# A change to a kernel

A Trainium2 kernel in raw Bass. Each change is traced through the code before it is run; then its result is given, and at the end why.

## The inputs

From the reference program:

~~~python
D_MODEL = 1024
BATCH = 1
SEQ = 512
DEPTH = 1
N_BRANCH = 3
MIX_W = D_MODEL // 2
RWKV_HEAD = 64
RWKV_HEADS = MIX_W // RWKV_HEAD
RWKV_DECAY_RANK = 64
RWKV_A_RANK = 64
RWKV_G_RANK = 128
RWKV_GN_EPS = RWKV_HEAD * 1e-5
S5_GROUP = 16
S5_GROUPS = MIX_W // S5_GROUP
S5_STATE = 64
GLA_HEADS = 4
GLA_DV = MIX_W // GLA_HEADS
GLA_DK = GLA_DV // 2
GLA_GATE_RANK = 16
GLA_GATE_NORM = 16.0
GLA_CHUNK = 64
N_MEM = 256
XA_HEADS = 4
XA_HEAD = D_MODEL // XA_HEADS
D_FF = 2816
CONV_W = 3
NORM_EPS = 1e-6
RWKV_SIZES = (MIX_W, MIX_W, MIX_W, RWKV_DECAY_RANK, RWKV_A_RANK, RWKV_G_RANK)
RWKV_COLS = 3 * MIX_W + RWKV_DECAY_RANK + RWKV_A_RANK + RWKV_G_RANK
S5_COLS = MIX_W
GLA_SIZES = (GLA_HEADS * GLA_DK, GLA_HEADS * GLA_DK, MIX_W, GLA_GATE_RANK, MIX_W)
GLA_COLS = 2 * GLA_HEADS * GLA_DK + 2 * MIX_W + GLA_GATE_RANK
GATE_COLS = N_BRANCH * D_MODEL
IN_SIZES = (RWKV_COLS, S5_COLS, GLA_COLS, GATE_COLS)
N_IN = RWKV_COLS + S5_COLS + GLA_COLS + GATE_COLS
DEPTH_2 = 2
def setup_inputs(seed=0):
    out = dict(first_inputs(seed))
    for name, value in second_inputs(seed + 1).items():
        if name != "x":
            out[name + "_2"] = value
    return out
def setup_inputs(seed=0):
    import zlib
    import numpy as np
    out = dict(_drawn_inputs(seed))
    spreads = {}
    factors = {'rw_w_up': 3.807,
     'rw_a0': 4.933,
     'rw_k_k': 8.0,
     'rw_k_a': 8.0,
     'rw_ln_w': 8.0,
     'rw_ln_b': 8.0,
     's5_a_re': 64.0,
     's5_a_im': 40.856,
     's5_b_re': 58.808,
     's5_b_im': 57.624,
     's5_c_re': 58.96,
     's5_c_im': 57.256,
     's5_log_step': 42.312,
     's5_b_glu': 8.0,
     'gla_norm': 8.0,
     'norm_mem': 8.0,
     'norm_xattn': 8.0,
     'norm_ffn': 3.951,
     'ffn_conv_b': 3.916,
     'ctx_2': 4.053,
     'norm_mix_w_2': 3.673,
     'attn_q_norm_2': 8.0,
     'attn_k_norm_2': 8.0,
     'hgrn_out_norm_2': 6.91,
     'norm_ffn_w_2': 3.218}
    for name, (base, spread) in spreads.items():
        noise = np.random.default_rng([zlib.crc32(name.encode()), seed]).standard_normal(out[name].shape)
        drawn = base * np.exp(spread * noise) if base else spread * noise
        out[name] = __import__('jax').numpy.asarray(drawn.astype(out[name].dtype))
    for name, factor in factors.items():
        out[name] = (out[name] * factor).astype(out[name].dtype)
    return out
~~~

## The kernel

This version passes the check below. Parts that the changes do not touch are left out, as marked.

~~~python
import math
from contextlib import ExitStack, contextmanager
import numpy as np
import concourse.bass as bass
from concourse import mybir
from concourse.alu_op_type import AluOpType as ALU
F32 = mybir.dt.float32
F32R = mybir.dt.float32r
ACT = mybir.ActivationFunctionType
AX = mybir.AxisListType
P = 128
D = 1024
DT = D // P
L = 512
CTX = 256
T = CTX + L
HALF = T // 2
MEM = 256
LAT, CTX_ = slice(CTX, T), slice(0, CTX)
# ... lines 20 to 59 left out
        self.sem, self.base = sem, 0
    def at(self, k, i=None, per=0):
        return self.base + k if i is None else i * per + (self.base + k)
# ... lines 63 to 66 left out
        self.eng, self.sem, self.n, self.i, self.per = eng, count.sem, count.base, None, 0
    def tick(self):
        self.n += 1
        return 1
    def now(self):
        return self.n if self.i is None else self.i * self.per + self.n
# ... lines 73 to 84 left out
        self.counts, self.made = {}, {}
# ... lines 86 to 93 left out
        self.tiles = 0
    def sb(self, name, shape, ctx=None, dtype=F32):
        self.made[name] = self.made.get(name, 0) + 1
        if self.made[name] > 1:
            name += f"_{self.made[name]}"
        return (ctx or self.ctx).enter_context(self.nc.sbuf_tensor(name, shape, dtype))
    def count(self, name):
        if name not in self.counts:
            self.counts[name] = Count(self.ctx.enter_context(self.nc.semaphore(name)))
        return self.counts[name]
    def vec(self, name, t=0, w=1):
        return self.V[:, VCOL[name] + t:VCOL[name] + t + w]
    def const(self, name, a=0, w=None):
        w = dict(CONSTS)[name] if w is None else w
        return self.K[:, CCOL[name] + a:CCOL[name] + a + w]
    @contextmanager
    def stage(self):
        ends = {}
        with self.nc.Block() as block:
            yield block, ends
        for name, k in ends.items():
            self.count(name).base += k
    def engine(self, eng, name, ends):
        return Steps(eng, self.count(name))
# ... lines 118 to 126 left out
    k.V = k.sb("vectors", [P, NV])
    k.K = k.sb("constants", [P, NC_])
    k.X = k.sb("residual", [P, DT, T])
    k.ring = k.sb("ring", [P, 2, SLOT])
    k.MOD = k.sb("modulation", [P, ADA_TILES, 2])
    k.BANKS = k.ctx.enter_context(nc.psum_tensor("banks", [P, 8, 512], F32))
    k.PS = [k.BANKS[:, b, :] for b in range(8)]
# ... lines 134 to 138 left out
        c.base = 8
    k.dve_steps = k.count("vector_steps")
    k.act_steps = k.count("scalar_steps")
# ... lines 142 to 156 left out
        def _(sp):
            sp.dma_start(k.out, k.X[:, :, LAT]).then_inc(stored.sem, 16)
            sp.wait_ge(stored.sem, 16)
# ... lines 160 to 162 left out
        self.hi = k.sb(name + "_high", [P, tiles, width], ctx, F32R)
        self.lo = k.sb(name + "_low", [P, tiles, width], ctx, F32R)
    def at(self, t, cols, rows=slice(0, P)):
        c = slice(cols.start - self.first, cols.stop - self.first)
        return self.hi[rows, t, c], self.lo[rows, t, c]
# ... lines 168 to 183 left out
        before = sum(1 for x in lay.owner[:n % lay.per_slot + 1] if x == name) + (n // lay.per_slot) * len(mine)
        return lay.k.emptied[name].sem, self.value(lay.k.emptied[name].base, len(mine), before)
class Layer:
    def __init__(self, k, section, nslots, tiles, nparts, on, split=False):
        self.k, self.tiles, self.nparts, self.split = k, tiles, nparts, split
# ... lines 189 to 242 left out
    cols = wide // kt
    rounded, ready = k.count("weights_rounded"), k.count("weights_split")
# ... lines 245 to 266 left out
        def made(count, place, n=1):
            s, i, j = place
            return count.at(s * tiles + j + n) if i is None else count.at(s * tiles + j + n, i, lay.body * tiles)
        def low(e, place):
            s, i, j = place
            b = (s * tiles + j) % 2
            e.eng.wait_ge(rounded.sem, made(rounded, place))
            low_part(e, by_k(WL, b), weights((lay.g0 + s) % 2, j), by_k(WH, b))
            e.eng.wait_ge(e.sem, e.now())
            e.eng.sem_inc(ready.sem, 1)
        with k.stage() as (block, ends):
            @block.sync
            def _(sp):
                lay.load_ahead(sp, keep_free)
# ... lines 281 to 336 left out
def norm(k, src, n, cols, gain, dst, scale=None, shift=None, ones="ones", scalefree=False):
    squared, summed, rooted = (k.count(x) for x in ("squared", "squares_summed", "rooted"))
    a, b = cols
    w = b - a
    made, rounded = k.count("norm_made"), k.count("norm_rounded")
# ... lines 342 to 369 left out
            def _(pe):
                for t in range(n):
                    pe.wait_ge(squared.sem, squared.at(t + 1))
                    pe.matmul(k.PS[4][:, 0:w], k.const("ones"), sq[:, t % 2, 0:w],
                              start=(t == 0), stop=(t == n - 1)).then_inc(summed.sem, 1)
# ... lines 375 to 406 left out
    e.eng.activation(out, mean, ACT.Ln, scale=scale, bias=eps[0:out.shape[0], :]).then_inc(e.sem, e.tick())
    e.eng.wait_ge(e.sem, e.now())
    e.eng.activation(out, out, ACT.Exp, scale=-0.5).then_inc(e.sem, e.tick())
# ... lines 410 to 412 left out
    X = k.X
    k.H = H = Split(k, "normed", L, s, first=CTX)
# ... lines 415 to 426 left out
        def _(v):
            v.sem_inc(k.emptied["vector"].sem, 8)
            v.sem_inc(k.emptied["scalar"].sem, 8)
            for x, eps in k.eps.items():
                v.memset(eps[:], x)
# ... lines 432 to 462 left out
        def _(v):
            e = k.engine(v, "vector_steps", ends)
            for t in range(n):
                v.tensor_copy(k.X[:, t, CTX:T], src[:, t, :]).then_inc(e.sem, e.tick())
                v.wait_ge(e.sem, e.now())
            ends["vector_steps"] = n
# ... lines 469 to 474 left out
def at(buf, t, a=None, b=None):
    a = 0 if a is None else a
    b = buf.shape[2] if b is None else b
    if isinstance(t, int):
        return buf[:, t, a:b]
    return buf[:, bass.ds(t, 1), a:b].rearrange("p a n -> p (a n)")
# ... lines 481 to 515 left out
                def _(v):
                    e = k.engine(v, "vector_steps", ends)
                    v.tensor_scalar(OM[:], k.vec("mu", 0, 16), -1.0, 1.0, ALU.mult, ALU.add).then_inc(e.sem, e.tick())
                    v.wait_ge(e.sem, e.now())
                    ends["vector_steps"] = 1
# ... lines 521 to 537 left out
    squashed, made, taken = k.count("squashed"), k.count("products_ready"), k.count("operands_ready")
# ... lines 539 to 545 left out
            def _(sp):
                sp.dma_start(WS[:], k.dram["rw_up"]).then_inc(fetched.sem, 16)
                for n in range(2):
                    ada_load(k, sp, n)
            @block.gpsimd
            def _(g):
                e = k.engine(g, "gpsimd_steps", ends)
                g.memset(CW[:], 0.0).then_inc(e.sem, e.tick())
                g.wait_ge(e.sem, e.now())
                g.sem_inc(cleared.sem, 1)
                ends["gpsimd_steps"] = 1
# ... lines 557 to 636 left out
        EL, EX, EN, BI, V = (buf(x) for x in ("el", "ex", "en", "bi", "v"))
# ... lines 638 to 659 left out
            def _(sp):
                for n in range(2, ADA_GROUPS):
                    sp.wait_ge(ada_used.sem, ada_used.at(n))
                    ada_load(k, sp, n)
                sp.wait_ge(ada_used.sem, ada_used.at(ADA_GROUPS + 1))
                k.load_slot(sp, k.place["gates0"] + 1)
            @block.gpsimd
            def _(g):
                e = k.engine(g, "gpsimd_steps", ends)
                with e.loop(L // C, 1) as i:
                    g.wait_ge(ada_used.sem, ada_used.at(1, i, PER_A))
                    g.tensor_copy(CWC[:], CW[:, :, bass.ds(i * (2 * PER_A), ADA_ROWS + 2 * PER_A)]).then_inc(e.sem, e.tick())
                    g.wait_ge(e.sem, e.now())
                    g.sem_inc(windowed.sem, 1)
                ends["gpsimd_steps"] = e.n - k.pool_steps.base
# ... lines 675 to 844 left out
    operands, products, rooted = k.count("operands_ready"), k.count("products_ready"), k.count("rooted")
# ... lines 846 to 891 left out
            def _(a):
                e = k.engine(a, "scalar_steps", ends)
                for t in range(MT):
                    a.wait_ge(products.sem, products.at(SUMS.index((2, t)) + 1))
                    inverse_root(e, B[:, t % 2, 1, :], k.PS[4 * (t % 2) + 2][:], 1.0 / 64, k.eps[GN_EPS])
                    a.sem_inc(rooted.sem, 1)
                ends["scalar_steps"] = 2 * MT
# ... lines 899 to 902 left out
        def keep(e, t, part, ps, at_):
            e.eng.activation(at(U, t), ps[:], ACT.Copy).then_inc(e.sem, e.tick())
            e.eng.wait_ge(e.sem, e.now())
# ... lines 906 to 915 left out
            def _(v):
                e = k.engine(v, "vector_steps", ends)
                v.tensor_tensor(Y[:], Y[:], S[:], ALU.mult).then_inc(e.sem, e.tick())
                v.wait_ge(e.sem, e.now())
                ends["vector_steps"] = 1
# ... lines 921 to 940 left out
        def _(sp):
            sp.dma_start(SB[:], k.dram["s5b"]).then_inc(fetched.sem, 16)
            sp.dma_start(SC[:], k.dram["s5c"]).then_inc(fetched.sem, 16)
            sp.dma_start(IOTA[:], k.dram["iota"]).then_inc(fetched.sem, 16)
# ... lines 945 to 1007 left out
        ends.update(small_weights_loaded=48, squashed=2, operands_ready=1)
    angles, tables, driven = k.count("angles_ready"), k.count("tables_ready"), k.count("drive_used")
    forced, turned, summed = k.count("products_ready"), k.count("operands_ready"), k.count("exps_ready")
# ... lines 1011 to 1027 left out
            def turn(i):
                x, tau = ANG[:, i % 2], W["tau"][:, i:i + 1]
                a.activation(x[:, 0, :], IOTA[:], ACT.Copy, scale=tau).then_inc(e.sem, e.tick())
                a.activation(x[:, 1, :], IOTA[:], ACT.Identity, scale=tau, bias=k.eps[0.25][:]).then_inc(e.sem, e.tick())
                a.wait_ge(e.sem, e.now())
                a.sem_inc(turns.sem, 1)
# ... lines 1034 to 1111 left out
        ends.update(turns_ready=ST, angles_ready=ST, tables_ready=ST, drive_used=ST, products_ready=ST, operands_ready=ST,
                    exps_ready=ST, exps_used=MT)
# ... lines 1114 to 1118 left out
        def keep(e, t, part, ps, at_):
            e.eng.activation(at(PG, t), ps[:], ACT.Copy).then_inc(e.sem, e.tick())
            e.eng.wait_ge(e.sem, e.now())
# ... lines 1122 to 1126 left out
    fetched, made, out, back = (k.count(x) for x in ("small_weights_loaded", "products_ready", "squashed", "operands_ready"))
# ... lines 1128 to 1132 left out
            def _(sp):
                sp.dma_start(WG[:], k.dram["gk_up"]).then_inc(fetched.sem, 16)
            @block.tensor
            def _(pe):
                pe.wait_ge(fetched.sem, fetched.at(16))
                for t in range(2):
                    mm = pe.matmul(k.PS[t][:], WG[0:16, t * P:t * P + P], GKD[0:16, :])
                mm.then_inc(made.sem, 1)
# ... lines 1141 to 1177 left out
        V, EE = k.sb("glc_v", [P, 2, 4, C], s), k.sb("glc_end", [P, 2, 2, 1], s)
# ... lines 1179 to 1287 left out
    squared, summed, rooted = (k.count(x) for x in ("squared", "squares_summed", "rooted"))
# ... lines 1289 to 1305 left out
            def _(pe):
                pe.wait_ge(squared.sem, squared.at(1))
                for h in range(4):
                    pe.matmul(k.PS[h][:], k.const("ones"), SQ[:, h, :]).then_inc(summed.sem, 1)
            @block.vector
            def _(v):
                e = k.engine(v, "vector_steps", ends)
                v.wait_ge(rooted.sem, rooted.at(1))
                v.scalar_tensor_tensor(OT[:], OT[:], k.vec("gla_norm"), SQ[:], ALU.mult, ALU.mult).then_inc(e.sem, e.tick())
                v.wait_ge(e.sem, e.now())
                v.tensor_tensor(Y[:], OT[:], PG[:, 8:12, :], ALU.mult).then_inc(e.sem, e.tick())
                v.wait_ge(e.sem, e.now())
                ends["vector_steps"] = 2
            ends.update(squared=1, squares_summed=4, rooted=1)
def cross_attention(k):
    X = k.X
    loaded = k.count("inputs_loaded")
    with ExitStack() as s0:
        H = Split(k, "normed", L, s0, first=CTX)
        with ExitStack() as s:
            MN = k.sb("memory", [P, DT, MEM], s)
            KT = k.sb("xa_keys", [P, DT, MEM], s)
            VT = k.sb("xa_values", [P, MEM // P, D], s)
# ... lines 1329 to 1331 left out
                def _(sp):
                    sp.dma_start(MN[:], k.dram["mem"]).then_inc(loaded.sem, 16)
                    sp.wait_ge(loaded.sem, loaded.at(16))
# ... lines 1335 to 1358 left out
class Rows:
    def __init__(self, parts, partition_start=0):
        (self.hi, self.lo), self.partition_start = parts, partition_start
class Job:
    def __init__(self, q, k, keys, queries, v, out):
        self.q, self.k, self.keys, self.queries, self.v, self.out = q, k, keys, queries, v, out
def attention(k, jobs, scale):
    units = [(j, qt) for j, job in enumerate(jobs) for qt in range(job.queries // P)]
    last_of = {}
    for u, (j, qt) in enumerate(units):
        last_of[j] = u
    n_units = len(units)
# ... lines 1371 to 1376 left out
    scored, maxed, exped, normed, turned, kept_s, kept_v, made, taken = (k.count(x) for x in (
        "scores_ready", "maximum_ready", "exps_ready", "probs_ready", "probs_turned", "turned_kept_scalar",
        "turned_kept_vector", "products_ready", "products_taken"))
    with ExitStack() as s:
        PB = k.sb("at_probs", [P, 2, kmax], s)
        PT = k.sb("at_turned", [P, 2, kmax // P, qmax], s)
        OS = k.sb("at_out", [P, 2, qmax], s)
        parted = k.count("output_parted")
        MX, NM, SM, RS = (k.sb("at_" + x, [P, 2], s) for x in ("max", "bias", "sum", "inverse"))
        with k.stage() as (block, ends):
# ... lines 1387 to 1438 left out
            def _(v):
# ... lines 1440 to 1465 left out
                def normalise(u):
                    x = slice(u % 2, u % 2 + 1)
                    probs = PB[:, u % 2, 0:jobs[units[u][0]].keys]
# ... lines 1469 to 1472 left out
                def keep(u):
                    j, qt = units[u]
# ... lines 1475 to 1478 left out
                    v.tensor_copy(PT[:, j % 2, 1:2 * n:2, qt * P:qt * P + P],
                                  k.PS[5][:, 0:n * P].rearrange("p (c n) -> p c n", n=P)).then_inc(kept_v.sem, 1)
# ... lines 1481 to 1492 left out
            def _(g):
                e = k.engine(g, "gpsimd_steps", ends)
                for n, (j, o) in enumerate(outs):
# ... lines 1496 to 1499 left out
                    g.tensor_copy(r.hi, x).then_inc(e.sem, e.tick())
# ... lines 1501 to 1503 left out
                    g.sem_inc(parted.sem, 1)
                ends["gpsimd_steps"] = e.n - k.pool_steps.base
            @block.scalar
            def _(a):
                e = k.engine(a, "scalar_steps", ends)
                def exponentials(u):
                    job = jobs[units[u][0]]
                    b, x = 2 * (u % 2), slice(u % 2, u % 2 + 1)
                    a.wait_ge(maxed.sem, maxed.at(u + 1))
                    if u >= 2:
                        a.wait_ge(turned.sem, turned.at(u - 1))
                    sc = k.BANKS[:].rearrange("p b n -> p (b n)")[:, b * 512:b * 512 + job.keys]
                    a.activation(PB[:, u % 2, 0:job.keys], sc, ACT.Exp, scale=scale, bias=NM[:, x],
                                 accum_out=SM[:, x]).then_inc(e.sem, e.tick())
                    a.wait_ge(e.sem, e.now())
                    a.sem_inc(exped.sem, 1)
                def keep(u):
                    j, qt = units[u]
                    a.wait_ge(turned.sem, turned.at(u + 1))
                    if qt == 0 and j >= 2:
                        a.wait_ge(made.sem, made.at(first_out[j - 1]))
                    n = jobs[j].keys // P // 2
                    a.activation(PT[:, j % 2, 0:2 * n:2, qt * P:qt * P + P],
                                 k.PS[4][:, 0:n * P].rearrange("p (c n) -> p c n", n=P),
                                 ACT.Copy).then_inc(kept_s.sem, 1)
# ... lines 1529 to 1535 left out
            ends.update(output_parted=len(outs), scores_ready=n_units, maximum_ready=n_units, exps_ready=n_units, probs_ready=n_units,
                        probs_turned=n_units, turned_kept_scalar=n_units, turned_kept_vector=n_units,
                        products_ready=len(outs), products_taken=len(outs))
def conv_ffn(k):
    X = k.X
    squashed = k.count("squashed")
    with ExitStack() as s:
        U = Split(k, "ffn_hidden", L, s, first=CTX, tiles=FT)
        with ExitStack() as s1:
            H = Split(k, "normed", L, s1, first=CTX)
# ... lines 1546 to 1575 left out
def both_parts(e, U, t, x):
    hi, lo = at(U.hi, t), at(U.lo, t)
    e.eng.tensor_copy(hi, x).then_inc(e.sem, e.tick())
# ... lines 1579 to 1581 left out
def second_block(k):
    s = k.arena2
    X = k.X
    norm(k, lambda t: X[:, t, LAT], DT, (0, L), lambda t: k.vec("norm_final", t), lambda t: X[:, t, LAT])
    MOD = k.MOD
    GN = k.sb("scaled_gains", [P, 4, DT, 2], s)
    modulation(k, MOD, GN)
    def normed(dst, layer, which, with_ctx=True):
        for c, cols in ((1, LAT), (0, CTX_)):
# ... lines 1591 to 1603 left out
    def swiglu_latent(up, down, layer):
        with ExitStack() as s1:
            U = Split(k, "ffn_hidden", L, s1, first=CTX, tiles=FT)
            with ExitStack() as s2:
                H = Split(k, "normed", L, s2, first=CTX)
# ... lines 1609 to 1625 left out
    def swiglu(H, up, down, layer, parts):
        with ExitStack() as s1:
            U = k.sb("ffn_hidden", [P, FT, T], s1)
            def act(e, t, part, ps, at_):
                a, b = (CTX, T) if part == 0 else (0, CTX)
# ... lines 1631 to 1639 left out
            linear(k, up, [H.operand(LAT), H.operand(CTX_)][:parts], act,
                   on=["scalar", "scalar", "vector", "vector"])
            gated(down, lambda c: lambda kk: U[:, kk, c], layer, 1, parts, kt=FT, tiles=1)
    with ExitStack() as s1:
        H = Split(k, "normed", T, s1)
        normed(H.at, 0, 0)
        gqa(k, H, lambda: gated("wo2", H.operand, 0, 0, 2))
        if k.upto == 20:
            return debug_copy(k, X[:, :, LAT], DT)
        normed(H.at, 0, 1)
        swiglu(H, "ffn_up2", "ffn_down2", 0, 2)
    if k.upto == 21:
        return debug_copy(k, X[:, :, LAT], DT)
    with ExitStack() as s1:
        OH = k.sb("hgrn_out", [P, DT, L], s1)
        with ExitStack() as s2:
            k.H = k.sb("normed", [P, DT, T], s2)
            normed(lambda t, cols: k.H[:, t, cols], 1, 0)
# ... lines 1658 to 1662 left out
    norm(k, lambda t: X[:, t, LAT], DT, (0, L), lambda t: k.vec("final2", t), lambda t: X[:, t, LAT])
def modulation(k, MOD, GN):
    with k.stage() as (block, ends):
        @block.sync
        def _(sp):
            sp.wait_ge(k.count("context_loaded").sem, 16)
        @block.vector
        def _(v):
            e = k.engine(v, "vector_steps", ends)
            for layer in range(2):
                for which in range(2):
                    row = 48 * layer + 24 * which + 8
                    w = k.vec("nffn2" if which else "nmix2", 8 * layer, 8)
                    v.scalar_tensor_tensor(GN[:, 2 * layer + which], MOD[:, row:row + 8, :], 1.0,
                                           w.rearrange("p (t a) -> p t a", a=1).to_broadcast([P, DT, 2]),
                                           ALU.add, ALU.mult).then_inc(e.sem, e.tick())
            v.wait_ge(e.sem, e.now())
            ends["vector_steps"] = 4
# ... lines 1681 to 1688 stand in the diff
                a, b = (CTX, T) if part == 0 else (0, CTX)
                e.eng.activation(at(buf, t, a, b), ps[:, 0:b - a], ACT.Copy).then_inc(e.sem, e.tick())
                e.eng.wait_ge(e.sem, e.now())
            return run
        linear(k, "q2", both, keep(Q), on="scalar")
        linear(k, "k2", both, keep(K), tiles=2, on="scalar")
        def keep_v(e, t, part, ps, at_):
            e.eng.tensor_copy(V[:, part, :], ps[:, 0:256]).then_inc(e.sem, e.tick())
# ... lines 1697 to 1723 stand in the diff
        with k.stage() as (block, ends):
            @block.sync
            def _(sp):
                sp.dma_start(ROPE[:], k.dram["rope"]).then_inc(fetched.sem, 16)
            ends["small_weights_loaded"] = 16
            def halves(x):
                return x.rearrange("p (a n) -> p a n", a=2)
# ... lines 1731 to 1736 stand in the diff
                    a.activation(SQ[:, x % 2], halves(tiles[x][0]), ACT.Square).then_inc(e.sem, e.tick())
                    a.wait_ge(e.sem, e.now())
                    a.sem_inc(squared.sem, 1)
                square(0)
                for x in range(n):
                    if x + 1 < n:
# ... lines 1743 to 1756 stand in the diff
                def sums(x):
                    pe.wait_ge(squared.sem, squared.at(x + 1))
                    if x >= 2:
                        pe.wait_ge(logged.sem, logged.at(x - 1))
# ... lines 1761 to 1773 stand in the diff
                def rope(x):
                    q = tiles[x][0][:, LAT]
                    v.wait_ge(swapped.sem, swapped.at(x + 1))
                    if x == 0:
                        v.wait_ge(fetched.sem, fetched.at(16))
                    v.tensor_tensor(RT[:], k.PS[4 + x % 2], ROPE[:, 1, :], ALU.mult).then_inc(e.sem, e.tick())
                    v.tensor_tensor(q, q, ROPE[:, 0, :], ALU.mult).then_inc(e.sem, e.tick())
                    v.wait_ge(e.sem, e.now())
                    v.tensor_tensor(q, q, RT[:], ALU.add).then_inc(e.sem, e.tick())
                    v.wait_ge(e.sem, e.now())
# ... lines 1784 to 1797 stand in the diff
    H = k.H
    NCH, NC_CTX, NC_LAT = T // C, CTX // C, L // C
    NS = C // SUB
    heads = DT
    g0 = k.place["hgrn"]
# ... lines 1803 to 1810 left out
    for d in range(2):
        USES += [("v_tok", d, b, "scalar") for b in range(3)] + [("scores", d, 0, "vector")]
        USES += [("k_tok", d, b, "vector") for b in range(3)] + [("update", d, b, "vector") for b in range(3)]
# ... lines 1814 to 1816 left out
    where = {u[:3]: x for x, u in enumerate(USES) if u}
    per_owner = {o: sum(1 for u in USES if u and u[3] == o) for o in ("vector", "scalar")}
# ... lines 1819 to 1822 left out
    def cleared(x, hp):
# ... lines 1824 to 1828 left out
        return n["cleared_by_" + o].sem, value("cleared_by_" + o, per_owner[o], sum(
            1 for u in USES[:x + 1] if u and u[3] == o) + h_off * per_owner[o], hp)
    with ExitStack() as s:
        def sb(name, shape):
            return k.sb("hg_" + name, shape, s)
        LB, ONE_LB, LT = sb("lb", [P, DT]), sb("one_less_lb", [P, DT]), sb("lb_t", [P, 3, DT])
        QS, GS = sb("q", [P, 2, L]), sb("gate", [P, 2, L])
        FS, KS, VS = (sb(x, [P, 2, 2, T]) for x in ("decay", "k", "v"))
        QD, QF = sb("q_sub", [P, 2, L]), sb("q_full", [P, 2, L])
        KI = [sb(f"k_sub{b}", [P, 2, NC_LAT, SUB * (b + 1)]) for b in range(NS)]
        KE = sb("k_end", [P, T])
        EE = sb("ends", [P, 2, NCH])
        KT, VT = sb("k_tok", [C, NCH, P]), sb("v_tok", [C, NCH, P])
        AT = sb("scores", [C, 2, NC_LAT, C])
        SS = sb("states", [P, NCH - 1, P])
        O, SQ = sb("o", [P, L]), sb("sq", [P, L])
        done, back = k.count("squashed"), k.count("operands_ready")
        with k.stage() as (block, ends):
            @block.vector
            def _(v):
                e = k.engine(v, "vector_steps", ends)
# ... lines 1850 to 1856 left out
                v.tensor_tensor(LT[:, 1, :], l0, LT[:, 0, :], ALU.subtract).then_inc(e.sem, e.tick())
                v.wait_ge(e.sem, e.now())
                v.tensor_tensor(LT[:, 2, :], l1, LT[:, 0, :], ALU.subtract).then_inc(e.sem, e.tick())
# ... lines 1860 to 1864 left out
                v.reciprocal(LT[:, 1, :], LT[:, 1, :]).then_inc(e.sem, e.tick())
# ... lines 1866 to 1872 left out
            def _(a):
                e = k.engine(a, "scalar_steps", ends)
                a.wait_ge(back.sem, back.at(1))
                a.activation(LT[:, 1:3, :], LT[:, 1:3, :], ACT.Exp).then_inc(e.sem, e.tick())
                a.wait_ge(e.sem, e.now())
                a.sem_inc(done.sem, 1)
                ends["scalar_steps"] = 1
            ends.update(squashed=1, operands_ready=1)
        ROUNDS = 3
        ACCS = [(0, 0), (1, 0), (2, 0), (2, 1), (3, 0), (3, 1), (4, 0), (4, 1)]
        NA = len(ACCS)
        cols_of = (LAT, CTX_)
        with k.stage() as (block, ends):
            @block.sync
            def _(sp):
                for h in range(heads):
                    for x, last in enumerate((4, NA)):
                        sp.wait_ge(n["projected"].sem, NA * h + last)
                        k.load_slot(sp, g0 + 2 * h + x + 2)
            @block.tensor
            def _(pe):
                def project(hp, first, last):
# ... lines 1895 to 1897 left out
                    for half in range(first, last):
                        x = half // 2
                        j, part = ACCS[x]
# ... lines 1901 to 1908 left out
                        for kk in range(DT // 2 * (half % 2), DT // 2 * (half % 2 + 1)):
                            w = (kk * 3 + j % 3) * P
                            mm = pe.matmul(k.PS[x % 4][:, 0:c.stop - c.start], k.ring[:, parity, w:w + P], H[:, kk, c],
                                           start=(kk == 0), stop=(kk == DT - 1))
                        if half % 2:
                            mm.then_inc(n["projected"].sem, 1)
# ... lines 1915 to 1922 left out
                def filled(mm):
                    mm.then_inc(n["bank_filled"].sem, 1)
                def mix(hp, nxt):
# ... lines 1926 to 1928 left out
                    for d in range(2):
                        for b in range(3):
                            ps = fill(hp, ("v_tok", d, b))
                            for c in range(4):
                                ch = 4 * b + c
                                mm = pe.transpose(ps[0:C, c * P:c * P + P], VS[:, pb, d, ch * C:ch * C + C],
# ... lines 1935 to 1940 left out
                        for c in range(NC_LAT):
                            for b in range(NS):
                                t0 = c * C + b * SUB
                                mm = pe.matmul(ps[0:SUB * (b + 1), t0:t0 + SUB], KI[b][:, d, c, :], QD[:, d, t0:t0 + SUB])
# ... lines 1945 to 1948 left out
                        for b in range(3):
                            ps = fill(hp, ("k_tok", d, b))
                            for c in range(4 if b < 2 else 3):
                                ch = 4 * b + c
                                mm = pe.transpose(ps[0:C, c * P:c * P + P], KE[:, ch * C:ch * C + C], k.const("ident"))
# ... lines 1954 to 1959 left out
                        for b in range(3):
                            ps = fill(hp, ("update", d, b))
                            for c in range(4 if b < 2 else 3):
                                ch = 4 * b + c
                                mm = pe.matmul(ps[:, c * P:c * P + P], KT[:, ch, :], VT[:, ch, :])
                            filled(mm)
                        project(nxt, *((14, 16) if d else (10, 12)))
                        pe.wait_ge(*cleared(where[("update", d, 2)], hp))
                        counted_turn(k, pe)
                        ps = fill(hp, ("out", d, 0))
                        for c in range(NC_LAT):
                            o = ps[:, c * C:c * C + C]
                            pe.matmul(o, SS[:, NC_CTX - 1 + c, :], QF[:, d, c * C:c * C + C], start=True, stop=False)
                            mm = pe.matmul(o, VT[:, NC_CTX + c, :], AT[:, d, c, :], start=False, stop=True)
# ... lines 1974 to 1986 left out
            def _(a):
                e = k.engine(a, "scalar_steps", ends)
                def project(hp, first, last):
# ... lines 1990 to 1992 left out
                    for x in range(first, last):
                        j, part = ACCS[x]
# ... lines 1995 to 1998 left out
                        if j == 0:
                            a.activation(QS[:, pb, :], ps, ACT.Copy).then_inc(e.sem, e.tick())
# ... lines 2001 to 2184 left out
    swap = np.zeros((P, P))
# ... lines 2186 to 2214 left out
def slots(w, tiles, n=None):
# ... lines 2216 to 2221 left out
    vec = {"norm_mix": columns(a["norm_mix"]), "mu": columns(a["rw_mu"], 16)}
# ... lines 2223 to 2228 left out
        vec[n] = columns(a[m])
# ... lines 2230 to 2237 left out
    vec["q_norm"] = columns(np.tile(a["attn_q_norm_2"].reshape(-1), 2))
    vec["k_norm"] = columns(np.tile(a["attn_k_norm_2"].reshape(-1), 2))
# ... lines 2240 to 2299 left out
~~~

## The check

Each version is built for the chip and then run in the instruction-level simulator with its race detector on. The run must end, and the outputs must be finite and agree with the reference within bounds. A version can fail by a data race, a semaphore race, a deadlock, NaN or inf, wrong values, a read of memory that it has not written, or a refusal by the build. The simulator fills memory that was never written with NaN and refuses most reads of bytes that still belong to an earlier tile. The race detector takes semaphore waits and drains, with what follows from them, as order. Queue order serves between TensorE's matmuls and transposes, except in the row-tile case below; on another engine it does not order a compute instruction's write after an earlier compute instruction's read, whatever the distance. It also counts as data races, when nothing orders them, two engines on one PSUM bank and 32-partition quadrant, reads included; two matmuls from different row tiles of one tiling mode into one bank and quadrant; and two Pool instructions in which different Q7 cores both read or both write the same 16 partitions, the cores being counted from each operand's start partition. A wait on an engine's compute instruction covers its earlier compute instructions. Most reads of SBUF or PSUM bytes last written under another tensor's name are refused, padding included.

## Change 1, to the kernel above

~~~diff
--- before.py
+++ after.py
@@ -1681,8 +1681,10 @@
 def gqa(k, H, project):
     with ExitStack() as s:
         Q = k.sb("gq_queries", [P, DT, T], s)
-        K = k.sb("gq_keys", [P, 2, T], s)
         V = k.sb("gq_values", [P, T // P, 256], s)
+        KH, KL = (k.sb("gq_keys_" + x, [P, 4, T], s, F32R) for x in ("high", "low"))
+        s1 = s.enter_context(ExitStack())
+        K = k.sb("gq_keys", [P, 2, T], s1)
         both = [H.operand(LAT), H.operand(CTX_)]
         def keep(buf):
             def run(e, t, part, ps, at_):
@@ -1697,27 +1699,221 @@
             e.eng.wait_ge(e.sem, e.now())
         linear(k, "v2", [H.operand(slice(m * P, m * P + P)) for m in range(T // P)], keep_v, tiles=1,
                weights_move=True)
-        tiles = [(Q[:, t, :], "q_norm") for t in range(DT)] + [(K[:, t, :], "k_norm") for t in range(2)]
-        heads_norm_rope(k, tiles)
-        jobs = []
-        for cols, keys in ((LAT, T), (CTX_, CTX)):
-            for t in range(DT):
-                for p in range(2):
-                    r, kv = slice(64 * p, 64 * p + 64), 2 * (t // 4) + p
-                    jobs.append(Job(q=[Q[r, t, cols]], k=[K[r, t // 4, 0:keys]], keys=keys,
-                                    queries=cols.stop - cols.start,
-                                    v=[lambda c, kv=kv: V[:, c, 64 * kv:64 * kv + 64]],
-                                    out=[Rows(H.at(t, cols, r), 64 * p)]))
-        attention(k, jobs, 1.0 / 8)
+        tiles = [(K[:, t, :], "k_norm") for t in range(2)] + [(Q[:, t, :], "q_norm") for t in range(DT)]
+        heads_norm_rope(k, tiles, KH, KL)
+        s1.close()
+        pair_attention(k, Q, KH, KL, V, H, 1.0 / 8)
     project()
-def heads_norm_rope(k, tiles):
+def pair_attention(k, Q, KH, KL, V, H, scale):
+    pairs = [(t, LAT, T) for t in range(DT)] + [(t, CTX_, CTX) for t in range(DT)]
+    groups = [(j, qt) for j, (t, cols, keys) in enumerate(pairs) for qt in range((cols.stop - cols.start) // P)]
+    units = [(g, p) for g in range(len(groups)) for p in range(2)]
+    first_group, last_group = {}, {}
+    for g, (j, qt) in enumerate(groups):
+        first_group.setdefault(j, g)
+        last_group[j] = g
+    n_units, n_groups, n_pairs = len(units), len(groups), len(pairs)
+    scored, maxed, exped, inverted, normed, turned, kept_s, kept_v, multiplied, high_taken, low_taken = (
+        k.count(x) for x in ("scores_ready", "maximum_ready", "exps_ready", "sums_inverted", "probs_ready", "probs_turned",
+                             "turned_kept_scalar", "turned_kept_vector", "group_multiplied",
+                             "output_high_taken", "products_taken"))
+    rounded, parted = k.count("queries_rounded"), k.count("queries_parted")
+    with ExitStack() as s:
+        QS = k.sb("pa_queries", [P, 2, 2, L], s, F32R)
+        PB = k.sb("pa_probs", [P, 3, T], s)
+        PT = k.sb("pa_turned", [P, 2, 2, T // P, P], s)
+        MX, NM, SM, RS = (k.sb("pa_" + x, [P, 4], s) for x in ("max", "bias", "sum", "inverse"))
+        flat = k.BANKS[:].rearrange("p b n -> p (b n)")
+        def of(u):
+            g, p = units[u]
+            j, qt = groups[g]
+            t, cols, keys = pairs[j]
+            return g, p, j, qt, t, cols, keys
+        def split_at(keys):
+            n = keys // P
+            return n, (n * 2 + 2) // 3 if n > 2 else 1
+        def rows(p):
+            return slice(64 * p, 64 * p + 64)
+        with k.stage() as (block, ends):
+            @block.tensor
+            def _(pe):
+                def score(u):
+                    g, p, j, qt, t, cols, keys = of(u)
+                    if qt == 0 and p == 0:
+                        pe.wait_ge(parted.sem, parted.at(j + 1))
+                    if u >= 2:
+                        pe.wait_ge(exped.sem, exped.at(u - 1))
+                    b, kv = 2 * (u % 2), 2 * (t // 4) + p
+                    q = QS[:, j % 2, p, qt * P:qt * P + P]
+                    for c in range(0, keys, 512):
+                        w = min(512, keys - c)
+                        pe.matmul(k.PS[b + c // 512][:, 0:w], q, KH[:, kv, c:c + w], start=True, stop=False)
+                        mm = pe.matmul(k.PS[b + c // 512][:, 0:w], q, KL[:, kv, c:c + w], start=False, stop=True)
+                    mm.then_inc(scored.sem, 1)
+                def turn(u):
+                    keys = of(u)[6]
+                    n, a = split_at(keys)
+                    pe.wait_ge(normed.sem, normed.at(u + 1))
+                    if u:
+                        pe.wait_ge(kept_s.sem, kept_s.at(u))
+                        pe.wait_ge(kept_v.sem, kept_v.at(u))
+                    for c in range(n):
+                        x = c if c < a else c - a
+                        mm = pe.transpose(k.PS[4 + (c >= a)][:, x * P:x * P + P],
+                                          PB[:, u % 3, c * P:c * P + P], k.const("ident"))
+                    mm.then_inc(turned.sem, 1)
+                def multiply(g):
+                    j, qt = groups[g]
+                    t, cols, keys = pairs[j]
+                    pe.wait_ge(kept_s.sem, kept_s.at(2 * g + 2))
+                    pe.wait_ge(kept_v.sem, kept_v.at(2 * g + 2))
+                    if qt == 0 and j >= 2:
+                        pe.wait_ge(high_taken.sem, high_taken.at(j - 1))
+                        pe.wait_ge(low_taken.sem, low_taken.at(j - 1))
+                    n = keys // P
+                    for c in range(n):
+                        for p in range(2):
+                            kv = 2 * (t // 4) + p
+                            mm = pe.matmul(k.PS[6 + j % 2][rows(p), qt * P:qt * P + P], V[:, c, 64 * kv:64 * kv + 64],
+                                           PT[:, g % 2, p, c, :], start=(c == 0), stop=(c == n - 1))
+                    mm.then_inc(multiplied.sem, 1)
+                score(0)
+                score(1)
+                for u in range(n_units + 3):
+                    if u + 2 < n_units:
+                        score(u + 2)
+                    if u % 2 == 1 and u >= 3 and (u - 3) // 2 < n_groups:
+                        multiply((u - 3) // 2)
+                    if u < n_units:
+                        turn(u)
+            @block.vector
+            def _(v):
+                e = k.engine(v, "vector_steps", ends)
+                def part(j):
+                    t, cols, keys = pairs[j]
+                    w = cols.stop - cols.start
+                    v.wait_ge(rounded.sem, rounded.at(j + 1))
+                    for p in range(2):
+                        v.tensor_tensor(QS[rows(1 - p), j % 2, p, 0:w], Q[rows(p), t, cols],
+                                        QS[rows(p), j % 2, p, 0:w].bitcast(F32), ALU.subtract).then_inc(e.sem, e.tick())
+                    v.wait_ge(e.sem, e.now())
+                    v.sem_inc(parted.sem, 1)
+                def maximum(u):
+                    keys = of(u)[6]
+                    b, x = 2 * (u % 2), slice(u % 4, u % 4 + 1)
+                    v.wait_ge(scored.sem, scored.at(u + 1))
+                    v.tensor_reduce(MX[:, x], flat[:, b * 512:b * 512 + keys], AX.X, ALU.max).then_inc(e.sem, e.tick())
+                    v.wait_ge(e.sem, e.now())
+                    v.tensor_scalar(NM[:, x], MX[:, x], -scale, None, ALU.mult).then_inc(maxed.sem, 1)
+                def invert(u):
+                    x = slice(u % 4, u % 4 + 1)
+                    v.wait_ge(exped.sem, exped.at(u + 1))
+                    v.reciprocal(RS[:, x], SM[:, x]).then_inc(inverted.sem, 1)
+                def keep(u):
+                    g, p, j, qt, t, cols, keys = of(u)
+                    n, a = split_at(keys)
+                    v.wait_ge(turned.sem, turned.at(u + 1))
+                    if p == 0 and g >= 2:
+                        v.wait_ge(multiplied.sem, multiplied.at(g - 1))
+                    v.tensor_copy(PT[:, g % 2, p, a:n, :],
+                                  k.PS[5][:, 0:(n - a) * P].rearrange("p (c n) -> p c n", n=P)).then_inc(kept_v.sem, 1)
+                def low(j):
+                    t, cols, keys = pairs[j]
+                    hi, lo = H.at(t, cols)
+                    v.wait_ge(high_taken.sem, high_taken.at(j + 1))
+                    v.tensor_tensor(lo, k.PS[6 + j % 2][:, 0:cols.stop - cols.start], hi.bitcast(F32),
+                                    ALU.subtract).then_inc(low_taken.sem, 1)
+                part(0)
+                part(1)
+                maximum(0)
+                for u in range(n_units + 6):
+                    if u + 1 < n_units:
+                        maximum(u + 1)
+                    if u < n_units:
+                        invert(u)
+                    if 1 <= u <= n_units:
+                        keep(u - 1)
+                    if u < n_units and units[u] == (first_group[groups[units[u][0]][0]], 1):
+                        j = groups[units[u][0]][0]
+                        if 1 <= j and j + 1 < n_pairs:
+                            part(j + 1)
+                    if u >= 5 and (u - 5) % 2 == 0 and (u - 5) // 2 < n_groups:
+                        g = (u - 5) // 2
+                        if g == last_group[groups[g][0]]:
+                            low(groups[g][0])
+                v.wait_ge(low_taken.sem, low_taken.at(n_pairs))
+                ends["vector_steps"] = e.n - k.dve_steps.base
+            @block.gpsimd
+            def _(g):
+                for u in range(n_units):
+                    x = slice(u % 4, u % 4 + 1)
+                    probs = PB[:, u % 3, 0:of(u)[6]]
+                    g.wait_ge(inverted.sem, inverted.at(u + 1))
+                    g.tensor_scalar(probs, probs, RS[:, x], 1.0, ALU.mult, ALU.mult).then_inc(normed.sem, 1)
+            @block.scalar
+            def _(a):
+                e = k.engine(a, "scalar_steps", ends)
+                def part(j):
+                    t, cols, keys = pairs[j]
+                    w = cols.stop - cols.start
+                    if j >= 2:
+                        a.wait_ge(scored.sem, scored.at(2 * last_group[j - 2] + 2))
+                    for p in range(2):
+                        a.activation(QS[rows(p), j % 2, p, 0:w], Q[rows(p), t, cols], ACT.Copy).then_inc(e.sem, e.tick())
+                    a.wait_ge(e.sem, e.now())
+                    a.sem_inc(rounded.sem, 1)
+                def exponentials(u):
+                    keys = of(u)[6]
+                    b, x = 2 * (u % 2), slice(u % 4, u % 4 + 1)
+                    a.wait_ge(maxed.sem, maxed.at(u + 1))
+                    if u >= 3:
+                        a.wait_ge(turned.sem, turned.at(u - 2))
+                    a.activation(PB[:, u % 3, 0:keys], flat[:, b * 512:b * 512 + keys], ACT.Exp, scale=scale, bias=NM[:, x],
+                                 accum_out=SM[:, x]).then_inc(e.sem, e.tick())
+                    a.wait_ge(e.sem, e.now())
+                    a.sem_inc(exped.sem, 1)
+                def keep(u):
+                    g, p, j, qt, t, cols, keys = of(u)
+                    n, c = split_at(keys)
+                    a.wait_ge(turned.sem, turned.at(u + 1))
+                    if p == 0 and g >= 2:
+                        a.wait_ge(multiplied.sem, multiplied.at(g - 1))
+                    a.activation(PT[:, g % 2, p, 0:c, :], k.PS[4][:, 0:c * P].rearrange("p (c n) -> p c n", n=P),
+                                 ACT.Copy).then_inc(kept_s.sem, 1)
+                def high(j):
+                    t, cols, keys = pairs[j]
+                    a.wait_ge(multiplied.sem, multiplied.at(last_group[j] + 1))
+                    a.activation(H.at(t, cols)[0], k.PS[6 + j % 2][:, 0:cols.stop - cols.start],
+                                 ACT.Copy).then_inc(high_taken.sem, 1)
+                part(0)
+                part(1)
+                exponentials(0)
+                for u in range(n_units + 6):
+                    if u + 1 < n_units:
+                        exponentials(u + 1)
+                    if 1 <= u <= n_units:
+                        keep(u - 1)
+                    if u < n_units and units[u] == (first_group[groups[units[u][0]][0]], 1):
+                        j = groups[units[u][0]][0]
+                        if 1 <= j and j + 1 < n_pairs:
+                            part(j + 1)
+                    if u >= 5 and (u - 5) % 2 == 0 and (u - 5) // 2 < n_groups:
+                        g = (u - 5) // 2
+                        if g == last_group[groups[g][0]]:
+                            high(groups[g][0])
+                ends["scalar_steps"] = e.n - k.act_steps.base
+            ends.update(scores_ready=n_units, maximum_ready=n_units, exps_ready=n_units, sums_inverted=n_units,
+                        probs_ready=n_units, probs_turned=n_units, turned_kept_scalar=n_units, turned_kept_vector=n_units,
+                        group_multiplied=n_groups, output_high_taken=n_pairs,
+                        products_taken=n_pairs, queries_rounded=n_pairs, queries_parted=n_pairs)
+def heads_norm_rope(k, tiles, KH, KL):
     squared, summed, rooted, normed, swapped, turned = (k.count(x) for x in (
         "squared", "squares_summed", "rooted", "operands_ready", "products_ready", "products_taken"))
-    logged = k.count("logs_ready")
+    logged, keyed = k.count("logs_ready"), k.count("keys_rounded")
     n = len(tiles)
     with ExitStack() as s:
         SQ = k.sb("hn_squares", [P, 2, 2, T // 2], s)
-        RS = k.sb("hn_roots", [P, n, 2, T // 2], s)
+        RS = k.sb("hn_roots", [P, 2, 2, T // 2], s)
         RT = k.sb("hn_turned", [P, L], s)
         ROPE = k.sb("hn_cos_sin", [P, 2, L], s)
         fetched = k.count("small_weights_loaded")
@@ -1731,6 +1927,7 @@
             @block.scalar
             def _(a):
                 e = k.engine(a, "scalar_steps", ends)
+                a.preload_act_table_set("natural_log_exp_and_others")
                 def square(x):
                     if x >= 2:
                         a.wait_ge(summed.sem, summed.at(x - 1))
@@ -1743,14 +1940,24 @@
                         square(x + 1)
                     a.wait_ge(summed.sem, summed.at(x + 1))
                     b = 2 * (x % 2)
-                    a.activation(RS[:, x], k.BANKS[:, b:b + 2, 0:T // 2], ACT.Ln, scale=1.0 / 64,
+                    if x >= 2:
+                        a.wait_ge(normed.sem, normed.at(x - 1))
+                    a.activation(RS[:, x % 2], k.BANKS[:, b:b + 2, 0:T // 2], ACT.Ln, scale=1.0 / 64,
                                  bias=k.eps[NORM_EPS][:]).then_inc(e.sem, e.tick())
                     a.wait_ge(e.sem, e.now())
                     a.sem_inc(logged.sem, 1)
-                for x in range(n):
-                    a.activation(RS[:, x], RS[:, x], ACT.Exp, scale=-0.5).then_inc(e.sem, e.tick())
+                    a.activation(RS[:, x % 2], RS[:, x % 2], ACT.Exp, scale=-0.5).then_inc(e.sem, e.tick())
                     a.wait_ge(e.sem, e.now())
                     a.sem_inc(rooted.sem, 1)
+                    if x in (3, 4):
+                        m = x - 3
+                        a.wait_ge(turned.sem, turned.at(m + 1))
+                        for p in range(2):
+                            own, other = slice(64 * p, 64 * p + 64), slice(64 - 64 * p, 128 - 64 * p)
+                            for r in (own, other):
+                                a.activation(KH[r, 2 * m + p, :], tiles[m][0][own, :], ACT.Copy).then_inc(e.sem, e.tick())
+                        a.wait_ge(e.sem, e.now())
+                        a.sem_inc(keyed.sem, 1)
                 ends["scalar_steps"] = e.n - k.act_steps.base
             @block.tensor
             def _(pe):
@@ -1761,13 +1968,16 @@
                     for c in range(2):
                         mm = pe.matmul(k.PS[2 * (x % 2) + c][:, 0:T // 2], k.const("pair"), SQ[:, x % 2, c, :])
                     mm.then_inc(summed.sem, 1)
-                for x in range(n):
-                    sums(x)
-                for x in range(n):
+                def swap(x):
                     pe.wait_ge(normed.sem, normed.at(x + 1))
                     if x >= 2:
                         pe.wait_ge(turned.sem, turned.at(x - 1))
                     pe.matmul(k.PS[4 + x % 2], k.const("swap"), tiles[x][0][:, LAT]).then_inc(swapped.sem, 1)
+                for x in range(n + 2):
+                    if x < n:
+                        sums(x)
+                    if x >= 2:
+                        swap(x - 2)
             @block.vector
             def _(v):
                 e = k.engine(v, "vector_steps", ends)
@@ -1784,14 +1994,23 @@
                     v.sem_inc(turned.sem, 1)
                 for x, (q, gain) in enumerate(tiles):
                     v.wait_ge(rooted.sem, rooted.at(x + 1))
-                    v.scalar_tensor_tensor(halves(q), halves(q), k.vec(gain), RS[:, x], ALU.mult, ALU.mult).then_inc(e.sem, e.tick())
+                    v.scalar_tensor_tensor(halves(q), halves(q), k.vec(gain), RS[:, x % 2], ALU.mult, ALU.mult).then_inc(e.sem, e.tick())
                     v.wait_ge(e.sem, e.now())
                     v.sem_inc(normed.sem, 1)
                     if x:
                         rope(x - 1)
+                    if x in (5, 6):
+                        m = x - 5
+                        v.wait_ge(keyed.sem, keyed.at(m + 1))
+                        for p in range(2):
+                            own, other = slice(64 * p, 64 * p + 64), slice(64 - 64 * p, 128 - 64 * p)
+                            for r in (own, other):
+                                v.tensor_tensor(KL[r, 2 * m + p, :], tiles[m][0][own, :], KH[own, 2 * m + p, :].bitcast(F32),
+                                                ALU.subtract).then_inc(e.sem, e.tick())
+                        v.wait_ge(e.sem, e.now())
                 rope(n - 1)
                 ends["vector_steps"] = e.n - k.dve_steps.base
-            ends.update(logs_ready=n, squared=n, squares_summed=n, rooted=n, operands_ready=n, products_ready=n, products_taken=n)
+            ends.update(keys_rounded=2, logs_ready=n, squared=n, squares_summed=n, rooted=n, operands_ready=n, products_ready=n, products_taken=n)
 STEPS_A = 1 + 2 * 7 + 1 + 10 + 3 + 1 + 3 + 2
 STEPS_V = 2 + 2 * 6 + 2 * (1 + 6 + 1 + 4 + 3 + 11 + 1) + 3
 def hgrn(k, OH):
~~~

### Trace

**1. The diff, hunk by hunk.**
- `gqa` head: new F32R tiles `KH`, `KL` [128, 4, 768]. `K` moves into an inner stack `s1`.
- `gqa` tail: the tile order becomes two K tiles, then eight Q tiles (n = 10). `s1.close()` follows, then the new `pair_attention` with `QS`, `PB` (3 slots), `PT`, `MX/NM/SM/RS` (4 slots). Scores use banks 0-3, transposes 4-5, outputs 6-7.
- `heads_norm_rope`: new count `keyed`; `RS` goes from n slots to 2.
- ScalarE: a table preload, a wait on `normed` before Ln, Exp moved into the same loop, `KH` written at x = 3, 4.
- TensorE: `sums` and `swap` interleaved as `sums(x)`, `swap(x - 2)`.
- VectorE: reads `RS[:, x % 2]`, writes `KL` at x = 5, 6; `keys_rounded=2`.

**2. Does the interleaved `heads_norm_rope` close a cycle?**
- TensorE order: sums0, sums1, sums2, swap0, sums3, swap1, up to sums9, swap7, swap8, swap9.
- VectorE order: norm0, norm1, rope0, norm2, rope1, and so on. `rope(x)` waits `swapped.at(x + 1)`.
- rope0 needs swap0, which follows sums2. sums2 needs `squared.at(3)` and `logged.at(1)`. ScalarE issues square(2) at the top of trip x = 1, waiting only `summed.at(1)`. Met.
- Ln(2) waits `summed.at(3)` and `normed.at(1)`. Both arrive, then norm2 follows rope0.
- In general rope(x−1) needs swap(x−1), behind sums(x+1). That needs square(x+1), issued in trip x, and logged x. VectorE already holds `rooted.at(x + 1)`, so both are done.
- At x = 3, ScalarE waits `turned.at(1)` (rope0), which needs nothing past trip 1. At x = 4 it waits `turned.at(2)` (rope1, after norm2, behind sums3), which is met.
- VectorE at x = 5 waits `keyed.at(1)`, raised in trip 3.
- The last trip: `rope(9)` needs swap9, which waits `normed.at(10)` and `turned.at(8)`. Both precede it on VectorE.

No cycle forms.

**3. `RS` with two slots.** Ln(x) overwrites the slot that norm(x−2) read. `a.wait_ge(normed.sem, normed.at(x - 1))` is exactly norm(x−2), incremented after VectorE's own wait. Exp(x−2) was waited on by ScalarE itself. Ordered.

**4. `KH` and `KL`.** `KH[r, 2m+p]` is written for both halves from `tiles[m][0][own]`, after the rope of tile m, so all 128 partitions and 4 slots are covered. The `KL` subtract reads K and `KH[own]`, which start on the same partition (0 or 64), so the two SBUF inputs share a quadrant, as the Trainium skill page "VectorE: DVE Perf Modes" requires. Only the output moves to the other half. `keyed` orders it after ScalarE's writes. These writes end in a wait on the engine's own count.

**5. Score algebra.** `QS[rows(p), ., p]` holds the high part of q and `QS[rows(1 - p), ., p]` the low part. Both halves of `KH` hold the high part of k, and both halves of `KL` its low part. The two 128-row matmuls give (qh+ql)·kh + (qh+ql)·kl. `kv = 2 * (t // 4) + p` matches slot `2 * m + p`. `part` on VectorE reads two inputs that both start at `rows(p)`. Every `QS` byte read is written under that name first, in columns 0:w.

**6. Score banks.** There are 32 latent and 16 context groups, so 96 units and 16 pairs. With 768 keys, unit u uses banks b, b+1 with b = 0 or 2. score(u) waits `exped.at(u - 1)`, which is exp(u−2). That exp waited `maxed` of u−2, which followed the reduce and VectorE's own wait. exp(u) reads the banks after max(u) has finished, and max(u+1) reads the other pair. No two engines meet on one bank.

**7. Does `pair_attention` deadlock?**
- TensorE trip u issues score(u+2), which needs exp(u), issued in ScalarE's trip u−1. exp(u) waits max(u) and turn(u−3), both earlier.
- turn(u) needs norm(u), from invert(u) in VectorE's trip u. That follows maximum(u+1), which needs score(u+1) from TensorE's trip u−1. It also needs keep(u−1). On ScalarE that keep follows exp(u+1), which needs max(u+1) and turn(u−2). Met.
- keep(2g) waits `multiplied.at(g - 1)`, multiply(g−2), issued at trip 2g−1 before turn(2g−1).
- multiply(g), at trip 2g+3, waits for keep(2g+1) from trip 2g+2. The last is g = 47 at trip 97, inside `range(99)`.
- part(j+1) runs in trip 2·first_group[j]+1 and waits for scores up to unit 2·first_group[j]−1, already issued. For context pairs (first group f, four units), TensorE needs `parted` at score(2f+4), in trip 2f+2. From TensorE, VectorE's trip 2f+1 needs nothing later than score(2f+2) and turn(2f). Met.
- Context pair j, multiply(f) at trip 2f+3, needs high and low of pair j−2, whose last group is f−3. They are issued at trip 2(f−3)+5 = 2f−1. The final high and low come at trip 99, inside `range(102)`.

All waits are satisfiable, and the totals in `ends.update` are 96, 48 and 16, matching the increments.

**8. Buffer reuse in attention.**
- `PB` slot u%3: exp(u) waits `turned.at(u - 2)`, which is turn(u−3), and that waited for norm(u−3).
- `NM`: max(u) follows score(u), which follows exp(u−2), so exp(u−4) has read it.
- `MX`: its reader max(u−4) is covered through `maxed`, exp, score.
- `SM`, `RS`: exp(u) follows turn(u−3), norm(u−3) and invert(u−3). That covers invert(u−4) and, by the earlier-instruction rule, norm(u−4) before invert(u).
- `QS`: ScalarE part(j) waits for the last score of j−2, which came after `parted` of j−2. VectorE waits `rounded`.
- `PT`: unit p = 1 writes after its engine passed the p = 0 wait on `multiplied`.
- Banks 4 and 5: `split_at(768)` gives n = 6, a = 4, so 512 and 256 columns. `split_at(256)` gives 2, 1. ScalarE reads bank 4 and VectorE bank 5. turn(u) waits for both keeps of u−1.

Each reuse has its wait.

**9. Two open groups in bank 6 or 7.** `multiply` interleaves p = 0 (partitions 0-63) and p = 1 (64-127), each with `start=(c == 0)`. By the Trainium skill page "PSUM — Partial Sum Buffer", a first matmul clears bits only on the quadrants it writes, and groups in different quadrants are independent. A later qt clears bits over finished columns but leaves their data. Both matmuls contract over 128 rows, so these are column tiles, which may share a bank. high(j) waits for the last multiply, low(j) waits `high_taken`, and pair j+2 waits for both. Pair j+1 writes the other bank.

**10. Operands and space.**
- GpSimd touches only SBUF, in place from partition 0. Consecutive instructions share cores per partition.
- Allocation order is Q, V, KH, KL, K, so `s1.close()` frees the top tile. Whatever lands there is written before it is read.
- In `heads_norm_rope`, `KH`/`KL` add 24576 bytes per partition and `RS` drops from 30720 to 6144, a net of zero.
- In attention, `QS` 8192 + `PB` 9216 + `PT` 12288 = 29696 bytes. The old `PT` at 768 keys and 512 queries held 24576, `PB` 6144 and `OS` 4096, with `K` 6144 live. The net growth is about 13 KiB. The total cannot be formed from the printed lines.
- The Trainium skill does not say anything about `preload_act_table_set`. The page "ScalarE: Activation LUTs" names this set as holding exp and ln, with copy in every set.

**11. Weighing.** No certain fault was found in the waits, banks or values. The riskiest new access is the interleaved accumulation in banks 6 and 7, closed by `rows(p)` placing the groups in separate quadrants and by the `high_taken`/`low_taken` waits. What remains possible is a build refusal over space or the preload call, neither shown by the printed lines. The forecast is a pass.

Verdict before the run: it passes the check (chance of passing: 77 in 100).

### Result

The version passed the check. It also gave the right result on a Trainium2 chip.

## Why change 1 passed

A near version deadlocked:

~~~text
DeadlockException: Deadlock detected!
simulate(): machine quiescent with 9 timeline(s) still parked — deadlock:
  Core 0: DVE waits for PE, PE waits for ACT, ACT waits for DVE.
  The program has branches, so an instruction said to be still to come may never run.
  Core 0: DVE is stuck at I-11045 (EventSemaphore, just before kernel.py:1989): products_ready (Sem116) is 170 and must be >= 171. PE I-11007 (Matmult, kernel.py:1980) would add 1, but comes 15 instructions after I-10987, where PE is stuck; 25 more instructions would add to it.
[cut]
~~~

From that version to this one (the hunks that bear on the fault; 4 others are left out):

~~~diff
--- before.py
+++ after.py
@@ -1972,11 +1969,14 @@
                         mm = pe.matmul(k.PS[2 * (x % 2) + c][:, 0:T // 2], k.const("pair"), SQ[:, x % 2, c, :])
                     mm.then_inc(summed.sem, 1)
-                for x in range(n):
-                    sums(x)
-                for x in range(n):
+                def swap(x):
                     pe.wait_ge(normed.sem, normed.at(x + 1))
                     if x >= 2:
                         pe.wait_ge(turned.sem, turned.at(x - 1))
                     pe.matmul(k.PS[4 + x % 2], k.const("swap"), tiles[x][0][:, LAT]).then_inc(swapped.sem, 1)
+                for x in range(n + 2):
+                    if x < n:
+                        sums(x)
+                    if x >= 2:
+                        swap(x - 2)
             @block.vector
             def _(v):
~~~

The weakest place was ScalarE's two new waits on VectorE inside its loop: on `turned` before the `KH` copies, and on `normed` before Ln. Cutting `RS` to two slots needs `a.wait_ge(normed.sem, normed.at(x - 1))` before Ln, which makes ScalarE depend on VectorE inside the loop.

In the near version TensorE issued all ten `sums` before any swap. VectorE runs norm0 and norm1, then `rope(0)` waits `swapped.at(1)`. Ln(2) passes, but Ln(3) waits `normed.at(2)`, which is met, and Ln(4) waits `normed.at(3)`, norm2, which sits behind `rope(0)`. ScalarE stops earlier still: at x = 3 it waits `turned.at(1)`, raised only by `rope(0)`. So `logged` ends at 4 and `squared` at 5, and `sums(5)` waits `squared.at(6)` for ever.

This matches the message: "DVE waits for PE, PE waits for ACT, ACT waits for DVE". DVE needs `products_ready` (the count behind `swapped`) at 171. I-11007 is likely swap(0), and I-10987 likely the wait in `sums(5)`.

The rule comes from the code: a wait holds everything behind it on its queue. The passing version issues `swap(x - 2)` right after `sums(x)`, so swap(0) needs only `squared.at(3)`, `logged.at(1)` and `normed.at(1)`. The kernel before the change had the same TensorE order and was safe because ScalarE's added waits on `normed` and `turned` did not exist. The cycle consists of semaphore waits alone, so it would hang a chip as well (not run).

The trace in hindsight. The forecast was right. Step 2 decided it: it placed swap0 after sums2 and showed that `turned.at(1)` at x = 3 is then reachable, the wait that closes the near version's cycle. One detail of step 7 is false: for the first context pair (j = 8, f = 32) the last group of pair j−2 is 27, which is f−5 and not f−3. Its high and low are issued earlier still, so the conclusion stands. Step 11 named the interleaved groups in banks 6 and 7 as riskiest, while the near version broke on the TensorE order of step 2. Step 10 left the space total and `preload_act_table_set` open. The build accepted both. The chip run gave the right result, which agrees with the bank reasoning of step 9 and the partition-shifted writes of step 4.

To carry over. When a buffer is cut to two slots, or an engine gains a mid-loop wait on a later stage, recheck the issue order on every queue in the chain. A queue that issues all of one phase before the next can close a cycle that was absent before.
